# A change to a kernel

A Trainium2 kernel in raw Bass. Each change is traced through the code before it is run; then its result is given, and at the end why.

## The inputs

From the reference program:

~~~python
D_MODEL = 2048
BATCH = 1
SEQ = 128
DEPTH = 1
DEC_BATCH = 1
DEC_SEQ = 256
PAST_LEN = 128
GRID_W = 64
EPS = 1e-6
F32 = jnp.float32
SSD_HEADS = 16
SSD_HEADDIM = 64
SSD_INNER = SSD_HEADS * SSD_HEADDIM
SSD_GROUPS = 4
D_STATE = 64
CONV_W = 5
CHUNK = 128
XBC_DIM = SSD_INNER + 2 * SSD_GROUPS * D_STATE
N_HEADS = 16
KV_HEADS = 4
HEAD_DIM = 64
ATTN_INNER = N_HEADS * HEAD_DIM
KV_INNER = KV_HEADS * HEAD_DIM
Q_BLOCK = 128
ROPE_THETA = 10000.0
POOL_GROUPS = 4
POOL_INNER = 1024
POOL_GROUP_DIM = POOL_INNER // POOL_GROUPS
POOL_WINDOWS = (2, 4, 8, 16)
N_BRANCHES = 3
N_EXPERTS = 16
N_EXPERT_GROUPS = 4
EXPERTS_PER_GROUP = N_EXPERTS // N_EXPERT_GROUPS
TOP_K = 2
D_FF = 512
IN_SPLITS = (SSD_INNER, XBC_DIM, SSD_HEADS, SSD_HEADS, ATTN_INNER, KV_INNER, KV_INNER, POOL_INNER)
D_IN = SSD_INNER + XBC_DIM + 2 * SSD_HEADS + ATTN_INNER + 2 * KV_INNER + POOL_INNER + N_BRANCHES * D_MODEL
kernel_name = 'hybrid_dit_prefix_step'
~~~

The reference program's inputs, by name, type and shape:

~~~text
x_prompt: float32 [1, 128, 2048]
x_sample: float32 [1, 256, 2048]
cache_k: float32 [1, 1, 128, 4, 64]
cache_v: float32 [1, 1, 128, 4, 64]
state_ssd_fwd: float32 [1, 1, 16, 64, 64]
state_ssd_bwd: float32 [1, 1, 16, 64, 64]
c: float32 [1, 2048]
c_ctx: float32 [2048]
w_ada: float32 [1, 2048, 12288]
b_ada: float32 [1, 12288]
norm_mix: float32 [1, 2048]
norm_ffn: float32 [1, 2048]
w_in: float32 [1, 2048, 11296]
conv_w: float32 [1, 5, 1536]
conv_b: float32 [1, 1536]
a_log: float32 [1, 2, 16]
dt_bias: float32 [1, 2, 16]
d_skip: float32 [1, 16]
ssd_norm: float32 [1, 1024]
q_norm: float32 [1, 64]
k_norm: float32 [1, 64]
pool_w: float32 [1, 4, 256, 256]
pool_scale: float32 [1, 1024]
w_ssd_out: float32 [1, 1024, 2048]
w_attn_out: float32 [1, 1024, 2048]
w_pool_out: float32 [1, 1024, 2048]
w_out: float32 [1, 2048, 2048]
w_router: float32 [2048, 16]
b_router: float32 [16]
w_gate_ff: float32 [1, 16, 2048, 512]
w_up_ff: float32 [1, 16, 2048, 512]
w_down_ff: float32 [1, 16, 512, 2048]
norm_final: float32 [2048]
~~~

## The kernel

This version passes the check below. Parts that the changes do not touch are left out, as marked.

~~~python
import contextlib
import concourse.bass as bass
from concourse import mybir
from concourse.bass import ds
import numpy as np
F32 = mybir.dt.float32
F32R = mybir.dt.float32r
I32 = mybir.dt.int32
ACT = mybir.ActivationFunctionType
ALU = mybir.AluOpType
AX = mybir.AxisListType.X
P = 128
D = 2048
KB = D // P
T_CTX, T_LAT, T_PAST = 128, 256, 128
T = T_CTX + T_LAT
# ... lines 17 to 25 left out
TILE = 1024
R = 6
W = 3
LEAD = 2
ADA_BODY = KB // 2
ADA_FIRST, ADA_CHUNKS = 2 * D // 512, 6 * D // 512
ADA_START = [0, 4, 1, 5, 2, 6, 3, 7]
MIX_AT = [27, 28, 30, 31, 36, 38, 40, 42, 52, 53, 55, 57]
SSD_BLOCKS, ATT_BLOCKS, POOL_BLOCKS = 20, 12, 8
# ... lines 35 to 37 left out
class Steps:
    def __init__(self, eng, sem):
        self.eng, self.sem, self.n = eng, sem, 0
    def did(self, ins):
        ins.then_inc(self.sem, 1)
        self.n += 1
    def wait(self):
        self.eng.wait_ge(self.sem, self.n)
    def chain(self, ins):
        self.did(ins)
        self.wait()
# ... lines 49 to 51 left out
    for _ in range(3):
        st.chain(nc.vector.tensor_tensor(t, y, y, ALU.mult))
        st.chain(nc.vector.scalar_tensor_tensor(out=t, in0=t, scalar=-0.5, in1=v, op0=ALU.mult, op1=ALU.mult))
        st.chain(nc.vector.scalar_tensor_tensor(out=y, in0=t, scalar=1.5, in1=y, op0=ALU.add, op1=ALU.mult))
class Net:
    def __init__(self, nc, io):
        self.nc, self.io = nc, io
        self.at = (nc.sbuf_base + 63) // 32 * 32
        self.top = nc.sbuf_usable_end // 32 * 32
        sb = self.keep
# ... lines 62 to 65 left out
        self.mod_a = sb("mod_a", [P, KB, 2], F32)
        self.half_gate = sb("half_gate", [P, KB, 2], F32)
# ... lines 68 to 74 stand in the diff
        self.raw = sb("raw", [P, R, TILE], F32)
        self.whi = sb("whi", [P, W, TILE], F32R)
        self.wlo = sb("wlo", [P, W, TILE], F32R)
        self.arena = self.at
        self.bank = [nc.alloc_psum_tensor(f"bank{i}", [P, 512], F32) for i in range(8)]
        self.landed = [nc.alloc_semaphore(f"tile_landed{i}") for i in range(R)]
# ... lines 81 to 87 left out
        self.tile0 = 0
# ... lines 89 to 95 left out
        self.dense_tiles, self.moe_tiles = io.dense.shape[0] - R, io.moe.shape[0] - R
        merge_kinds = [kind for kind, _ in MERGE_ORDER] * 4
        kinds = ["ada"] * (ADA_FIRST * ADA_BODY) + ["own"] * (2 * (SSD_BLOCKS + ATT_BLOCKS)) + merge_kinds + merge_kinds \
            + ["own"] * (2 * POOL_BLOCKS) + merge_kinds + [kind for kind, _ in OUT_SLOTS]
        assert len(kinds) == self.dense_tiles
        self.own_tiles = [n for n, kind in enumerate(kinds) if kind == "own"]
# ... lines 102 to 104 left out
    def keep(self, name, shape, dt):
        t = self.nc.alloc_sbuf_tensor_at(name, shape, dt, offset=self.at)
# ... lines 107 to 112 stand in the diff
    def steps(self, dve):
        self.dve_steps.eng = dve
        return self.dve_steps
    def sem(self, name):
        return self.nc.alloc_semaphore(name)
    def tile(self, i, body, t):
        return i * body + self.tile0 + t
    def own(self, n):
# ... lines 121 to 123 left out
    def load(self, sp, n):
# ... lines 125 to 129 left out
        elif n >= R:
            sp.wait_ge(self.lo_done, self.own(n - R) + 1)
        src = self.io.dense[self.order[n]] if n < self.dense_tiles else self.io.moe[(n - self.dense_tiles) % self.moe_tiles]
        sp.dma_start(self.raw[:, n % R, :], src).then_inc(self.landed[n % R], 16)
    def wait_landed(self, eng, n):
        eng.wait_ge(self.landed[n % R], 16 * (n // R + 1))
    def split_high(self, act, k):
# ... lines 137 to 140 left out
        self.nc.scalar.activation(self.whi[:, k % W, :], self.raw[:, n % R, :], ACT.Copy).then_inc(self.hi_done, 1)
    def split_low(self, dve, k):
        n = self.place(k)
        dve.wait_ge(self.hi_done, k + 1)
        self.nc.vector.tensor_tensor(self.wlo[:, k % W, :], self.raw[:, n % R, :], self.whi[:, k % W, :].bitcast(F32),
                                     ALU.subtract).then_inc(self.lo_done, 1)
# ... lines 147 to 150 left out
    def pe_tile(self, pe, i, body, t, out, xhi, xlo, k0, blocks, between=None):
        n = self.own(self.tile(i, body, t))
        s = n % W
        pe.wait_ge(self.hi_done, n + 1)
        for kk in range(8):
            k, c = k0 + kk, slice(kk * P, kk * P + P)
            if kk == 6 and between is not None:
                next(between, None)
            self.nc.tensor.matmul(out, self.whi[:, s, c], xhi[:, k, :], start=(k == 0), stop=False)
            self.nc.tensor.matmul(out, self.whi[:, s, c], xlo[:, k, :], start=False, stop=False)
        pe.wait_ge(self.lo_done, n + 1)
        for kk in range(8):
            k, c = k0 + kk, slice(kk * P, kk * P + P)
            last = self.nc.tensor.matmul(out, self.wlo[:, s, c], xhi[:, k, :], start=False, stop=(k == blocks - 1))
        last.then_inc(self.used, 1)
    def tiles_done(self, i, body, t):
        return self.own(self.tile(i, body, t)) + 1
# ... lines 168 to 185 left out
PART_CHUNKS = (ADA_FIRST + 0, ADA_FIRST + 12)
# ... lines 187 to 195 left out
def part_add(N, eng, ops, i, body, n):
    a, kk, g = n // 4, n // 2 % 2, n % 2
    p, k = i + N.ada0, 2 * a + kk
    done = 32 * (p - PART_CHUNKS[0]) + n
# ... lines 200 to 205 left out
    else:
        eng.wait_ge(N.s_part, done - 1)
# ... lines 208 to 217 left out
    N.folded = p + 1
# ... lines 219 to 227 left out
    N.folded = p + 1
# ... lines 229 to 235 left out
def cond_bias(N, dve, p, ch, bank=6, at=0):
# ... lines 237 to 245 left out
def ada_row(N, act, i):
    act.wait_ge(N.ada_used, (i + N.ada0 + 1 - N.by_dve) * ADA_BODY)
    N.nc.scalar.activation(N.ada_rows[:, :], N.bank[7][:, :], ACT.Copy).then_inc(N.ada_sems[0], 1)
# ... lines 249 to 268 left out
    for _ in range(slots):
        yield
class Scan(Side):
    STEPS = 30
    def __init__(self, N):
        self.N = N
        S, keep, sem = N.S, N.keep, N.sem
# ... lines 276 to 279 left out
        after, N.at = N.at, S["xs_at"]
        S["hi"] = self.ohi = keep("ssd_out_hi", [P, 8, T], F32R)
        S["lo"] = self.olo = keep("ssd_out_lo", [P, 8, T], F32R)
        N.at = max(N.at, after)
# ... lines 284 to 295 left out
        N.at = csb_at
        self.dv, self.du, self.ds, self.dq, self.dp, self.dr, self.dsp = [
            keep("dt_" + n, [32, T], F32) for n in ("v", "u", "s", "q", "p", "r", "sp")]
        N.at = S["ptl_at"] = csb_at
        S["v"] = keep("v_heads", [P, 2, T], F32)
        N.at = N.merged_at
# ... lines 302 to 320 left out
    MID, END, NEXT = (1, 2), (127, 128), (2, 1)
    def parts(self, n):
# ... lines 323 to 325 left out
    def sp(self, sp):
        io = self.N.io
# ... lines 328 to 354 left out
    def pe(self, pe):
        N, B, nc = self.N, self.N.bank, self.N.nc
# ... lines 357 to 401 left out
        for n, (g, d) in enumerate(self.steps):
# ... lines 403 to 422 left out
            for hh in range(4):
                y = B[5 + hh // 2][64 * (hh % 2):64 * (hh % 2) + 64, :]
                first, nxt = self.MID[d], self.NEXT[d]
# ... lines 426 to 438 left out
    def act(self, act):
        N, B, A = self.N, self.N.bank, self.N.nc.scalar.activation
# ... lines 441 to 466 left out
        for n, (g, d) in enumerate(self.steps):
# ... lines 468 to 476 left out
            for h in range(4):
                for c in range(NCH):
                    hc = 16 * d + 4 * g + h
                    A(row[:, h, c * P:(c + 1) * P], row[:, h, c * P:(c + 1) * P], ACT.Relu, bias=cstok[:, c, hc:hc + 1],
                      scale=-1.0).then_inc(self.s_d, 1)
# ... lines 482 to 492 left out
        for _ in range(3):
# ... lines 494 to 500 left out
        N, B, V = self.N, self.N.bank, self.N.nc.vector
# ... lines 502 to 520 left out
        st.chain(V.scalar_tensor_tensor(out=dp[:, :], in0=dp[:, :], scalar=1.0, in1=ds_[:, :], op0=ALU.add, op1=ALU.mult))
# ... lines 522 to 593 left out
        for _ in range(3):
# ... lines 595 to 611 left out
def mix_phase(N):
    nc, io, body, chunks, tiles = N.nc, N.io, ADA_BODY, ADA_FIRST, ADA_FIRST * ADA_BODY
    sem = N.sem
# ... lines 615 to 617 left out
    N.cond_sum = N.keep_top("cond_sum", [P, 2], F32)
    xt = N.xt = N.merged
    N.at = N.arena
    S = N.S = {}
# ... lines 622 to 628 left out
    PADW = T + 8
    N.at = S["xs_at"] - 4 * (PADW - 4) * 4
    acc = N.keep("conv_sums", [P, 2, PADW - 4], F32)
    th = N.keep("conv_tanh", [P, 2, PADW - 4], F32)
    N.at = S["q_at"]
    wdh = N.keep("w_dt_hi", [P, KB, P], F32R)
    wdl = N.keep("w_dt_lo", [P, KB, P], F32R)
    N.at = S["btok_at"]
# ... lines 637 to 647 left out
    consts_in, x_in = sem("consts_in"), [sem(f"x_in{b}") for b in range(4)]
# ... lines 649 to 653 left out
    N.ada_sems, N.ada0 = (s_row, s_fold, s_add), chunks
    scan.s_fin = s_fin
    N.evac, N.blk0 = sem("block_evacuated"), blocks
    N.gate_read, N.out_read, N.m0 = sem("gate_bank_read"), sem("out_bank_read"), 0
    B = N.bank
    with nc.Block() as block:
        @block.sync
        def _(sp):
            sp.dma_start(cond[:, :, :], io.cond).then_inc(loaded, 16)
            for n in range(4):
                N.load(sp, n)
            sp.dma_start(N.ident[:, :], io.ident).then_inc(consts_in, 16)
            sp.dma_start(N.gains[:, :, :], io.gains).then_inc(consts_in, 16)
            sp.dma_start(bada[:, :], io.b_ada).then_inc(consts_in, 16)
            for n in range(4, R):
                N.load(sp, n)
            for n in range(R, tiles + R):
                if n in (10, 13, 16, 19):
                    b = (n - 10) // 3
                    sp.dma_start(xt[:, 4 * b:4 * b + 4, :], io.x[:, 4 * b:4 * b + 4, :]).then_inc(x_in[b], 16)
                if n == tiles:
                    sp.dma_start(wdt[:, :, :], io.w_dt).then_inc(s_ld, 16)
                    sp.dma_start(cw[:, :, :], io.conv).then_inc(s_ld, 16)
                N.load(sp, n)
            beside = scan.sp(sp)
            for n in range(tiles + R, tiles + 2 * blocks + R):
                N.load(sp, n)
                next(beside, None)
            for _ in beside:
                pass
            sp.wait_ge(s_ld, 32)
        @block.gpsimd
        def _(pool):
            nc.gpsimd.memset(cst[:, :, :], 0.0).then_inc(s_zero, 1)
            nc.gpsimd.memset(N.ones[:, :], 1.0).then_inc(s_zero, 1)
            nc.gpsimd.memset(wdh[:, :, :].bitcast(F32), 0.0).then_inc(s_pads, 1)
            nc.gpsimd.memset(wdl[:, :, :].bitcast(F32), 0.0).then_inc(s_pads, 1)
            nc.gpsimd.memset(pad[:, :, :], 0.0).then_inc(s_pads, 1)
        @block.scalar
        def _(act):
# ... lines 694 to 727 left out
            def evacuate(b):
                act.wait_ge(N.used, 2 * b + 2)
                out = B[b % 2][:, 0:T]
                if b < zb:
                    act.wait_ge(s_conv, b + 1)
                    A(pad[:, b % 2, 2:2 + T_CTX], out[:, 0:T_CTX], ACT.Copy)
                    A(pad[:, b % 2, 6 + T_CTX:6 + T], out[:, T_CTX:T], ACT.Copy).then_inc(N.evac, 1)
                elif b < zb + 8:
# ... lines 736 to 738 left out
                    A(q[:, 6 + j % 2, :], out, ACT.Tanh, scale=0.5).then_inc(s_zt, 1)
                    A(z[:, j, :], out, ACT.Copy).then_inc(N.evac, 1)
                else:
# ... lines 742 to 746 left out
                    A(q[:, j, :] if j < 8 else kf[:, j - 8, 0:T] if j < 10 else v[:, j - 10, :], out, ACT.Copy).then_inc(N.evac, 1)
            for s in range(2 * blocks):
                N.act_hi(act, 0, 0, tiles + s)
                if s == 0:
                    A(wdh[:, :, 0:32], wdt[:, :, :], ACT.Copy).then_inc(s_dhi, 1)
                if s % 2 == 0 and s:
                    evacuate(s // 2 - 1)
                if s % 2 == 1 and 5 <= s < 2 * zb + 5:
                    b = (s - 5) // 2
                    act.wait_ge(s_conv, b + 3)
                    A(th[:, b % 2, :], acc[:, b % 2, :], ACT.Tanh, scale=0.5).then_inc(s_xtanh, 1)
# ... lines 758 to 762 left out
        def _(dve):
# ... lines 764 to 791 left out
            def mix_low(k):
                dve.wait_ge(s_mhi, 2 * k + 2)
                for g, (a, b) in enumerate(SEG):
                    V.scalar_tensor_tensor(out=N.hlo[:, k, a:b], in0=tmp[:, k % 4, a:b], scalar=N.mods[:, k, g:g + 1],
                                           in1=N.hhi[:, k, a:b].bitcast(F32), op0=ALU.add, op1=ALU.subtract).then_inc(s_mlo, 1)
# ... lines 797 to 816 left out
            for s in range(2 * blocks):
                N.dve_lo(dve, 0, 0, tiles + s)
                if s == 1:
                    dve.wait_ge(s_dhi, 1)
                    V.tensor_tensor(wdl[:, :, 0:32], wdt[:, :, :], wdh[:, :, 0:32].bitcast(F32), ALU.subtract).then_inc(s_dlo, 1)
# ... lines 822 to 852 left out
        def _(pe):
# ... lines 854 to 875 left out
            for s in range(2 * blocks):
# ... lines 877 to 882 left out
                N.pe_tile(pe, 0, 0, tiles + s, B[s // 2 % 2][:, 0:T], N.hhi, N.hlo, 8 * (s % 2), KB)
                if s == 6:
                    pe.wait_ge(s_dlo, 1)
                    for k in range(KB):
                        nc.tensor.matmul(B[7][:, 0:T], wdh[:, k, :], N.hhi[:, k, :], start=(k == 0), stop=False)
                        nc.tensor.matmul(B[7][:, 0:T], wdh[:, k, :], N.hlo[:, k, :], start=False, stop=False)
                        last = nc.tensor.matmul(B[7][:, 0:T], wdl[:, k, :], N.hhi[:, k, :], start=False, stop=(k == KB - 1))
# ... lines 890 to 892 left out
                pass
    N.tile0 += tiles + 2 * blocks
# ... lines 895 to 901 stand in the diff
    mt = None if first else N.keep("merge_tmp_" + name, [P, T], F32)
    iters = MERGE_TILES // 12
    slots = [(i, t, kind, o) for i in range(iters) for t, (kind, o) in enumerate(MERGE_ORDER)]
    side = side or Side()
    gate_bank, out_bank = N.bank[0][:, 0:T], N.bank[1][:, 0:T]
    with nc.Block() as block:
        @block.sync
        def _(sp):
            beside = side.sp(sp)
            for n in range(N.tile0 - lead, N.tile0 + iters * body):
                N.load(sp, n + R)
                next(beside, None)
            for _ in beside:
                pass
        @block.gpsimd
        def _(pool):
            side.pool(pool)
            if parts == "pool":
                for i in range(iters):
                    if i:
                        pool.wait_ge(N.ada_sems[1], N.ada0 + i)
                    for n in range(4 * ADA_BODY):
                        part_add(N, pool, nc.gpsimd, i, body, n)
        @block.scalar
        def _(act):
            beside = side.act(act)
            for s in range(lead):
                N.act_hi(act, 0, 0, s - lead)
                if s % 2 == 1:
                    side.evacuate(act, s // 2, N.tiles_done(0, 0, s - lead))
                next(beside, None)
            for i, t, kind, o in slots:
                if kind == "ada":
                    continue
                N.act_hi(act, i, body, t)
                if o % 3 == 2:
                    m = i * 4 + o // 3
                    act.wait_ge(N.out_read, N.m0 + m + 1)
                    act.wait_ge(N.used, N.own(N.tile(i, body, t)))
# ... lines 941 to 946 stand in the diff
                pass
        @block.vector
        def _(dve):
            st = N.steps(dve)
            beside = side.dve(dve, st)
            def merge(i, t, o):
                m = i * 4 + o // 3
                dve.wait_ge(N.gate_read, N.m0 + m + 2)
                dve.wait_ge(N.used, N.tiles_done(i, body, t))
                acc = N.merged[:, m, :]
                nc.vector.scalar_tensor_tensor(out=acc if first else mt[:, :], in0=gt[:, :], scalar=1.0, in1=out_bank,
# ... lines 958 to 964 stand in the diff
                    for n in range(4 * ADA_BODY):
                        part_add(N, dve, nc.vector, i, body, n)
                        yield
            adding = condition() if parts == "dve" else iter(())
            for s in range(lead):
                N.dve_lo(dve, 0, 0, s - lead)
                next(beside, None)
            for _ in range(PART_STEPS[2]):
                next(adding, None)
            for i, t, kind, o in slots:
                if kind == "ada":
                    continue
                N.dve_lo(dve, i, body, t)
# ... lines 978 to 983 stand in the diff
                    ada_add(N, dve, i - 1)
                for _ in range(PART_STEPS[o % 3]):
                    next(adding, None)
            merge(*before)
            ada_add(N, dve, iters - 1)
            for _ in beside:
                pass
        @block.tensor
        def _(pe):
            beside = side.pe(pe)
            def fold(i):
                if not parts:
                    ada_fold(N, pe, i)
                else:
                    part_fold(N, pe, i + N.ada0)
            def middle(i, o):
                if side.steps(12 * i + o) == 2:
                    next(beside, None)
                if o == 1 and i > 0:
                    side.fold_free(pe)
                    fold(i - 1)
                yield
            for s in range(lead):
                if s % 2 == 0:
                    pe.wait_ge(N.evac, N.blk0 + s // 2 + 1)
                N.pe_tile(pe, 0, 0, s - lead, N.bank[s // 2 % 2][:, 0:T], N.hhi, N.hlo, 8 * (s % 2), KB)
                next(beside, None)
            for i, t, kind, o in slots:
                if kind == "ada":
                    if not parts:
                        ada_product(N, pe, i, N.tile(i, body, t), o)
                    continue
                m = i * 4 + o // 3
                if lead and m == 0 and o % 3 != 1:
                    pe.wait_ge(N.evac, N.blk0 + lead // 2 + (1 if o == 0 else 2))
                between = middle(i, o)
                if o % 3 == 0:
                    pe.wait_ge(N.gate_read, N.m0 + m + 1)
                if o % 3 == 2:
                    pe.wait_ge(N.out_read, N.m0 + m + 1)
                    N.pe_tile(pe, i, body, t, out_bank, ohi, olo, 0, 8, between)
                else:
                    N.pe_tile(pe, i, body, t, gate_bank, N.hhi, N.hlo, 8 * (o % 3), KB, between)
                next(beside, None)
            for _ in beside:
                pass
            fold(iters - 1)
# ... lines 1031 to 1035 left out
class Attention(Side):
    def __init__(self, N):
        self.N = N
        S, keep, sem = N.S, N.keep, N.sem
        self.q, self.kf, self.v = S["q"], S["kf"], S["v"]
        N.at = S["ptl_at"]
        self.ptl = keep("probs_t_lat", [P, 2, 3, T_LAT], F32)
        end, N.at = N.at, S["ptl_at"] + 2 * T * 4
        self.sq = keep("head_squares", [P, 2, T], F32)
        N.at = max(N.at, end)
        self.vt = keep("v_tok", [P, 4, 256], F32)
        N.at = N.arena
        at = N.at
        self.sel = keep("head_sel", [P, 10, 32], F32)
        self.selt = keep("head_sel_t", [32, 10, P], F32)
        end, N.at = N.at, at
        self.pr = keep("probs", [P, 4, T], F32)
        N.at = max(N.at, end)
        self.cos, self.sin = keep("rope_cos", [P, T_LAT], F32), keep("rope_sin", [P, T_LAT], F32)
        self.rot = keep("rope_swap", [P, P], F32)
        self.qkg = keep("qk_gain", [P, 2], F32)
        self.ptc = keep("probs_t_ctx", [P, 2, T_CTX], F32)
        self.mx, self.nmx, self.sm, self.rc = [keep("softmax_" + n, [P, 4], F32) for n in ("max", "bias", "sum", "rec")]
        assert N.at + 4 * T <= S["xs_at"]
        self.s_ld, self.s_sq, self.s_sqs, self.s_rs, self.s_bc, self.s_nrm, self.s_rot, self.s_rope, self.s_vT, self.s_v, \
            self.s_out = [sem("at_" + n) for n in ("loads", "sq", "sqs", "rs", "bc", "nrm", "rot", "rope", "vT", "v", "out")]
        self.s_sc, self.s_mx, self.s_nmx, self.s_exp, self.s_rc, self.s_p, self.s_pt, self.s_pte, self.s_pv, self.s_o = [
            sem("at_" + n) for n in ("scores", "max", "bias", "exp", "rec", "probs", "probsT", "probsT_read", "pv", "o")]
        self.units, self.turned = [(j, t) for j in range(8) for t in range(3)], 0
# ... lines 1065 to 1070 left out
    def sp(self, sp):
        io = self.N.io
# ... lines 1073 to 1076 left out
        for _ in range(26):
            yield
        sp.wait_ge(self.s_nrm, 20)
        sp.dma_start(io.kout, self.kf[:, :, 0:T_CTX]).then_inc(self.s_out, 16)
        sp.wait_ge(self.s_v, 2)
        sp.dma_start(io.vout, self.vt[:, 0, :]).then_inc(self.s_out, 16)
        for _ in range(20):
# ... lines 1084 to 1087 left out
        N, B, mm, units = self.N, self.N.bank, self.N.nc.tensor.matmul, self.units
# ... lines 1089 to 1159 left out
        N, B, A, units = self.N, self.N.bank, self.N.nc.scalar.activation, self.units
# ... lines 1161 to 1170 left out
        for _ in range(12):
# ... lines 1172 to 1198 left out
    def dve(self, dve, st):
        N, B, V, units = self.N, self.N.bank, self.N.nc.vector, self.units
        U = len(units)
        for _ in range(11):
# ... lines 1203 to 1211 left out
        for i in range(7):
            if i < 5:
                for b in (2 * i, 2 * i + 1):
                    dve.wait_ge(self.s_bc, b + 1)
                    for (lo, hi) in SEG:
                        V.scalar_tensor_tensor(out=self.x(b, lo, hi), in0=self.x(b, lo, hi), scalar=self.qkg[:, b // 8:b // 8 + 1],
                                               in1=B[2 + b % 2][:, lo:hi], op0=ALU.mult, op1=ALU.mult).then_inc(self.s_nrm, 1)
# ... lines 1219 to 1251 left out
class HeadsSplit(Side):
    def __init__(self, N):
        self.N = N
        N.at = N.arena
        self.s_hi, self.s_lo = N.sem("heads_hi"), N.sem("heads_lo")
    def act(self, act):
        S = self.N.S
        for j in range(8):
            self.N.nc.scalar.activation(S["hi"][:, j, :], S["q"][:, j, :], ACT.Copy).then_inc(self.s_hi, 1)
        yield
    def dve(self, dve, st):
        S = self.N.S
        for j in range(8):
            dve.wait_ge(self.s_hi, j + 1)
            self.N.nc.vector.tensor_tensor(S["lo"][:, j, :], S["q"][:, j, :], S["hi"][:, j, :].bitcast(F32), ALU.subtract)\
                .then_inc(self.s_lo, 1)
        yield
    def pe(self, pe):
        yield
        pe.wait_ge(self.s_lo, 8)
class Pooling(Side):
    SUMS, PRODUCTS, HIGH, LOW = (4, 8, 12, 16), (7, 11, 15, 18), (8, 12, 16, 19), (9, 13, 17, 19)
    STEPS = 20
    def __init__(self, N):
        self.N = N
        N.at = N.arena
        S = N.S = {}
        keep = N.keep
        S["hi"] = self.ohi = keep("pool_out_hi", [P, 8, T], F32R)
        S["lo"] = self.olo = keep("pool_out_lo", [P, 8, T], F32R)
        self.width = 8 + T_CTX + 8 + T_LAT + 8
        self.at = (8, 8 + T_CTX + 8)
        self.pad = keep("pool_padded", [P, 2, 2, self.width], F32)
        self.sums = keep("pool_sums", [P, 2, 2, self.width], F32)
        self.inv = keep("pool_inv_count", [P, 4, T], F32)
        self.pw = keep("pool_w_sb", [P, 8, 256], F32)
        self.psc = keep("pool_scale_sb", [P, 8], F32)
        self.dif = keep("pool_diff", [P, 2, 2, T], F32)
        self.s_ld, self.s_dif, self.s_mm, self.s_hi, self.s_lo, self.s_zero = [
            N.sem("po_" + n) for n in ("loads", "diff", "mm", "hi", "lo", "zero")]
    def bank(self, i, e):
        return self.N.bank[2 + 2 * (i % 2) + e][:, 0:T]
    def sp(self, sp):
        io = self.N.io
# ... lines 1296 to 1301 left out
    def evacuate(self, act, b, done):
        N, (i, j) = self.N, divmod(b, 2)
# ... lines 1304 to 1307 left out
        act.wait_ge(N.used, done)
        for (lo, hi), o in zip(SEG, self.at):
            last = N.nc.scalar.activation(self.pad[:, i % 2, j, o:o + hi - lo], N.bank[b % 2][:, lo:hi], ACT.Copy)
        last.then_inc(N.evac, 1)
    def act(self, act):
        for u in range(self.STEPS):
            if u in self.HIGH:
# ... lines 1315 to 1318 left out
                for e in range(2):
                    act.wait_ge(self.s_mm, 2 * i + e + 1)
                    self.N.nc.scalar.activation(self.ohi[:, 2 * g + e, :], self.bank(i, e), ACT.Copy,
                                                scale=self.psc[:, 2 * g + e:2 * g + e + 1]).then_inc(self.s_hi, 1)
            yield
    def dve(self, dve, st):
        V, N = self.N.nc.vector, self.N
        def pooled(i):
# ... lines 1327 to 1341 left out
            for (lo, hi), o in zip(SEG, self.at):
                V.tensor_tensor(self.dif[:, i % 2, :, lo:hi], self.dif[:, i % 2, :, lo:hi], pad[:, :, o:o + hi - lo],
                                ALU.subtract).then_inc(self.s_dif, 1)
        def low(i):
            for e in range(2):
                b = 2 * POOL_ORDER[i] + e
                dve.wait_ge(self.s_hi, 2 * i + e + 1)
                V.scalar_tensor_tensor(out=self.olo[:, b, :], in0=self.bank(i, e), scalar=self.psc[:, b:b + 1],
                                       in1=self.ohi[:, b, :].bitcast(F32), op0=ALU.mult, op1=ALU.subtract).then_inc(self.s_lo, 1)
# ... lines 1351 to 1357 left out
    def pe(self, pe):
        for u in range(self.STEPS):
            if u in self.PRODUCTS:
# ... lines 1361 to 1365 left out
                if i >= 2:
                    pe.wait_ge(self.s_lo, 2 * i - 2)
# ... lines 1368 to 1370 left out
                                                       self.dif[:, i % 2, k, :], start=(k == 0), stop=(k == 1))
                    last.then_inc(self.s_mm, 1)
# ... lines 1373 to 1401 stand in the diff
    vi, vj = v.unsqueeze(2).to_broadcast(shape), v.unsqueeze(3).to_broadcast(shape)
    st.did(nc.vector.tensor_tensor(ahead, vi, vj, ALU.is_gt))
    st.chain(nc.vector.tensor_tensor(after, vi, vj, ALU.is_ge))
    st.chain(nc.vector.tensor_tensor(after, after, ahead, ALU.subtract))
    st.chain(nc.vector.tensor_tensor(after, after, before.unsqueeze(1).to_broadcast(shape), ALU.mult))
# ... lines 1407 to 1421 left out
class Experts:
    def __init__(self, N):
        sb, sem = N.keep, N.sem
        N.at, kept_top, N.top = N.arena, N.top, N.nc.sbuf_usable_end // 32 * 32
        N.gate_w = sb("half_gate_weights", [P, NCH, NE], F32)
        N.slot = sb("slot_in_group", [P, NCH, NG], F32)
        N.most = sb("most_in_group", [P, 1], I32)
        N.iota = sb("slot_numbers", [P, P], F32)
# ... lines 1430 to 1436 left out
        after, N.at = N.at, pick_at
        self.turn = sb("ident_and_w_router", [P, KB, P + NE], F32)
        assert N.at <= place_at
        N.at = place_at
        self.lgp = sb("logit_parts", [P, NCH * NE, KB], F32)
        self.xsq = sb("x_squares_out", [P, 2, T], F32)
        self.acc = sb("x_squares_sum", [P, T], F32)
        assert N.at <= after
        N.at = place_at
        self.row3 = sb("cond_row_last", [P, 512], F32)
        N.at = place_at + NCH * NE * KB * 4
        self.row2 = sb("cond_row_before", [P, 512], F32)
        at = N.at = after
# ... lines 1450 to 1456 left out
        after, N.at = N.at, at
        self.y = sb("y_normed", [P, KB, T], F32)
        self.sq = sb("y_squares", [P, 4, T], F32)
        self.diag = sb("root_diagonal", [P, NCH, P], F32)
        self.nv, self.ny, self.nt = [sb("y_root_" + n, [P, NCH], F32) for n in ("v", "y", "t")]
# ... lines 1462 to 1469 stand in the diff
        self.before = sb("index_before", [P, 4, 4], F32)
        self.tri = sb("tri_upto", [P, P], F32)
# ... lines 1472 to 1480 left out
        assert N.at <= kept_top
        N.at, N.top = after, kept_top
        names = ("picked", "place_tr", "place", "weights", "weights_sb", "steps", "gathered", "pair", "gated", "tanh",
                 "silu", "act", "act_tr", "act_hi", "act_lo", "y_hi", "y_lo", "scattered", "x_added", "gate_now",
                 "squares", "sums", "y", "y_stored", "diagonal", "root")
# ... lines 1486 to 1492 stand in the diff
    cond = {a: N.tile0 + OUT_SLOTS.index(("ada", a)) for a in range(iters * ADA_BODY)}
    ada0, rows0 = N.ada0, N.ada0 - N.by_dve
# ... lines 1495 to 1500 stand in the diff
    units = [(q, c) for q in range(KB // 2) for c in range(NCH)]
    ring = ((2, 3, 4), (5, 6, 0))
    flat = io.scratch.rearrange("a c -> (a c)")[0:2 * KB * P]
    two = lambda b: b.rearrange("p (a f) -> p a f", a=2)
    scale = N.mods[:, 4 * KB:5 * KB, :]
    shift = N.mods[:, 3 * KB:4 * KB, :]
    def seg(c):
        return 0 if c * P < T_CTX else 1
# ... lines 1509 to 1514 stand in the diff
                    sp.dma_start(E.turn[:, :, P:P + NE], io.w_router[:, :, 0:NE]).then_inc(s_ld, 16)
                    for dst, src in ((E.br[:, :], io.b_router), (E.before[:, :, :], io.before), (E.tri[:, :], io.tri[:, 0, :]),
                                     (N.iota[:, :], io.iota)):
                        sp.dma_start(dst, src).then_inc(s_ld, 16)
                if s == 4:
                    sp.wait_ge(s_rows, 1)
                    sp.dma_start(flat.rearrange("(q f) -> q f", f=P), E.rows[:, :]).then_inc(s_st, 16)
                if s == 7:
                    sp.wait_ge(s_st, 16)
# ... lines 1524 to 1529 stand in the diff
        def _(pool):
            nc.gpsimd.memset(E.shift[:, :, :, P:P + NE], 0.0).then_inc(s_zero, 1)
        @block.scalar
        def _(act):
            A = nc.scalar.activation
            def of_block(m):
                act.wait_ge(s_x, 4 + 2 * (m + 1))
                if m >= 2:
                    act.wait_ge(s_acc, max(1, m - 2))
# ... lines 1539 to 1544 stand in the diff
                if s == 1:
                    act.wait_ge(s_bt, 1)
                    A(E.rows[:, :], B[5][0:32, 0:P], ACT.Copy).then_inc(s_rows, 1)
# ... lines 1548 to 1550 left out
                if s == 3:
                    A(E.turn[:, :, 0:P], N.ident[:, :].unsqueeze(1).to_broadcast([P, KB, P]), ACT.Copy).then_inc(s_turn, 1)
                if s == 17:
                    act.wait_ge(s_cs, 1)
                    act.wait_ge(s_zero, 1)
                    A(E.shift[:, :, 0, P:P + NE], two(B[5][:, 0:2 * NE]), ACT.Copy).then_inc(s_cl, 1)
                if s == OUT_BETWEEN[-1] + 2:
                    act.wait_ge(N.ada_used, (rows0 + 1) * ADA_BODY)
                    A(N.ada_rows[:, :], B[7][:, :], ACT.Copy).then_inc(N.ada_sems[0], 1)
            of_block(KB - 1)
            act.wait_ge(N.used, N.own(own[OUT_OWN - 1]) + 1)
            for n, (q, c) in enumerate(units):
                if n == GAP_UNITS[ADA_BODY - 1] + 2:
                    act.wait_ge(N.ada_used, (rows0 + 2) * ADA_BODY)
                    act.wait_ge(N.ada_sems[1], ada0 + 1)
                    A(N.ada_rows[:, :], B[7][:, :], ACT.Copy).then_inc(N.ada_sems[0], 1)
                act.wait_ge(s_h, n + 1)
                A(N.hhi[:, 2 * q:2 * q + 2, c * P:(c + 1) * P], E.h[:, n % 4, :, 0:P], ACT.Copy).then_inc(s_hh, 1)
# ... lines 1569 to 1571 left out
            A(E.ex[:, :], E.lt[:, :], ACT.Exp, scale=-1.0).then_inc(s_ex, 1)
            act.wait_ge(N.ada_used, (rows0 + 3) * ADA_BODY)
            A(E.row2[:, :], B[7][:, :], ACT.Copy).then_inc(N.ada_sems[0], 1)
        @block.vector
        def _(dve):
# ... lines 1577 to 1579 left out
            V.scalar_tensor_tensor(out=N.mod_a[:, :, :], in0=scale, scalar=1.0,
                                   in1=N.gains[:, 1, :].unsqueeze(2).to_broadcast([P, KB, 2]), op0=ALU.add, op1=ALU.mult)\
                .then_inc(s_mod, 1)
            def of_block(m):
                dve.wait_ge(s_sq, m + 1)
                if m >= 2:
                    dve.wait_ge(s_acc, m - 1)
# ... lines 1587 to 1598 stand in the diff
                if s % 2 == 0 and s:
                    of_block(s // 2 - 1)
# ... lines 1601 to 1615 left out
            def low(n):
                q, c = units[n]
                dve.wait_ge(s_hh, n + 1)
                V.tensor_tensor(N.hlo[:, 2 * q:2 * q + 2, c * P:(c + 1) * P], E.h[:, n % 4, :, 0:P],
                                N.hhi[:, 2 * q:2 * q + 2, c * P:(c + 1) * P].bitcast(F32), ALU.subtract).then_inc(s_hl, 1)
# ... lines 1621 to 1631 left out
            before, bi, sc, ex, wt, rk, sel, gs, gr, gb = E.before, E.bi, E.sc, E.ex, E.wt, E.rk, E.sel, E.gs, E.gr, E.gb
# ... lines 1633 to 1661 left out
        @block.tensor
        def _(pe):
            mm = nc.tensor.matmul
            for s in range(OUT_OWN):
                if s % 2 == 0:
# ... lines 1667 to 1673 stand in the diff
                    nc.tensor.transpose(B[5][0:32, 0:P], shift.rearrange("p k g -> p (k g)"), N.ident[:, :]).then_inc(s_bt, 1)
                if s == 14:
# ... lines 1676 to 1716 left out
    N.top = nc.sbuf_usable_end // 32 * 32
# ... lines 1718 to 1724 left out
def expert_rounds(N, E):
    nc, B, body = N.nc, N.bank, NG // 2 * len(FF_ORDER)
    A, V = nc.scalar.activation, nc.vector
    first = N.tile0
# ... lines 1729 to 1736 left out
    with nc.Block() as block:
        @block.sync
        def _(sp):
            most = []
            def run(r):
                g0 = NG * r
                N.tile0 = first + 2 * body * r
                for n in range(N.tile0 if r else first + R - GAP_PICK, N.tile0 + R):
                    N.load(sp, n)
                for n in range(N.tile0 + R, N.tile0 + 2 * body):
                    N.load(sp, n)
                if r == 0:
                    most.append(sp.value_load(N.most[0:1, 0:1], min_val=0, max_val=T))
                for lo, hi in ((0, 4), (4, 8), (8, 12), (12, 14), (14, 16)):
                    sp.wait_ge(E.s_y, KB * r + hi)
                    sp.dma_start(N.io.y[:, lo:hi, :], E.y[:, lo:hi, :]).then_inc(E.s_out, 16)
                sp.wait_ge(E.s_out, 80 * (r + 1))
            rounds(sp, most, run)
        @block.scalar
        def _(act):
            most = []
            def run(r):
                g0 = NG * r
                N.tile0 = first + 2 * body * r
                def pair_in(n, k, bank):
                    act.wait_ge(E.s_ga, n + (k + 1))
                    A(E.pair[:, k, :, :, :].rearrange("p h g s -> p (h g s)"), B[bank][:, :], ACT.Copy).then_inc(E.s_pr, 1)
                def scale_block(n, m):
                    act.wait_ge(E.s_sc, n + (m + 1))
                    for g, (lo, hi) in enumerate(SEG):
                        A(B[6][:, lo:hi], B[6][:, lo:hi], ACT.Copy, scale=N.mods[:, 5 * KB + m, g:g + 1]).then_inc(E.s_gt, 1)
                def out_high(i, last_tile, c):
                    act.wait_ge(N.used, N.tiles_done(i, body, last_tile))
                    A(E.yhi[:, c * 512:(c + 1) * 512], B[2 + c][:, :], ACT.Copy).then_inc(E.s_yh, 1)
                def group(i, half):
                    for t in range(GL):
# ... lines 1773 to 1776 left out
                        for j in range(4):
                            if t == GATE_END[j] + 2:
                                act.wait_ge(N.used, N.tiles_done(i, body, half * GL + GATE_END[j]))
                                act.wait_ge(E.s_si, i * 8 + ((g0 + half) * 4 + j + 1))
                                A(E.th[:, :], B[(0, 7)[j % 2]][:, :], ACT.Tanh, scale=0.5).then_inc(E.s_th, 1)
                            if t == ACT_TR[j]:
                                act.wait_ge(E.s_at, i * 8 + ((g0 + half) * 4 + j + 1))
                                A(E.ahi[j % 2][:, :], B[6][:, :], ACT.Copy).then_inc(E.s_ah, 1)
# ... lines 1785 to 1792 left out
                if r == 0:
                    act.wait_ge(N.ada_used, rows_all * ADA_BODY)
                    A(E.row3[:, :], B[7][:, :], ACT.Copy).then_inc(N.ada_sems[0], 1)
                for g in range(NG):
                    act.wait_ge(E.s_ptr, NG * r + g + 1)
                    A(E.place[:, g + 1, :], B[g][:, 0:T], ACT.Copy).then_inc(E.s_pl, 1)
# ... lines 1799 to 1807 left out
                for m in range(KB):
# ... lines 1809 to 1813 left out
                    A(E.sq[:, m % 4, :], N.merged[:, m, :], ACT.Square).then_inc(E.s_sq, 1)
# ... lines 1815 to 1818 left out
        def _(dve):
            most = []
            def run(r):
# ... lines 1822 to 1839 left out
                def out_low(n, c):
                    dve.wait_ge(E.s_yh, n + (c + 1))
                    V.tensor_tensor(E.ylo[:, c * 512:(c + 1) * 512], B[2 + c][:, :], E.yhi[:, c * 512:(c + 1) * 512].bitcast(F32),
                                    ALU.subtract).then_inc(E.s_yl, 1)
# ... lines 1844 to 2045 left out
    N.tile0 = first + 2 * body * NCH
def build(nc, io):
    N = Net(nc, io)
    mix_phase(N)
    attention = Attention(N)
    N.parts = N.keep_top("cond_parts", [P, 2, 2, 512], F32)
# ... lines 2052 to 2062 stand in the diff
    return w.reshape(k // 1024, 8, P, n // P, P).transpose(3, 0, 2, 1, 4).reshape(n // P, k // 1024, P, TILE)
def blocks_b(w):
    k, n = w.shape
# ... lines 2066 to 2070 left out
def lay_out(a):
# ... lines 2072 to 2080 left out
    def beside(order, own, chunk):
        n = sum(kind == "own" for kind, _ in order)
        own = own.reshape(-1, n, P, TILE)
# ... lines 2084 to 2116 left out
        for lo, hi in SEG:
            t, n_tok = np.arange(hi - lo), hi - lo
            pool_inv[g, lo:hi] = 1.0 / (np.clip(t + w - w // 2, 0, n_tok) - np.clip(t - w // 2, 0, n_tok))
    n = dict(
        w_router=np.concatenate([a["w_router"], np.zeros((D, P - NE), f)], axis=1).reshape(KB, P, P).transpose(1, 0, 2),
        b_router=np.broadcast_to(a["b_router"], (P, NE)), iota=np.broadcast_to(np.arange(P, dtype=f), (P, P)),
        before=np.broadcast_to(np.tri(4, k=-1, dtype=f), (P, 4, 4)),
# ... lines 2124 to 2152 left out
    for n, shape in OUTPUTS:
# ... lines 2154 to 2157 left out
    y, k, v, st = [np.asarray(res["out_" + n]) for n, _shape in OUTPUTS]
    y = y.transpose(2, 1, 0).reshape(1, T, D)
    k = k.transpose(2, 1, 0).reshape(1, 1, T_CTX, KV, HD)
    st = st.reshape(2, HD, 2, 2, 4, HD).transpose(3, 2, 0, 4, 5, 1).reshape(2, 1, 1, SSD_H, HD, HD)
    return (np.ascontiguousarray(y[:, :T_CTX]), np.ascontiguousarray(y[:, T_CTX:]), np.ascontiguousarray(k),
            v.reshape(1, 1, T_CTX, KV, HD), np.ascontiguousarray(st[0]), np.ascontiguousarray(st[1]))
~~~

## The check

Each version is built for the chip and then run in the instruction-level simulator with its race detector on. The run must end, and the outputs must be finite and agree with the reference within bounds. A version can fail by a data race, a semaphore race, a deadlock, NaN or inf, wrong values, a read of memory that it has not written, or a refusal by the build. The simulator fills memory that was never written with NaN and refuses most reads of bytes that still belong to an earlier tile. The race detector takes semaphore waits and drains, with what follows from them, as order. Queue order serves between TensorE's matmuls and transposes, except in the row-tile case below; on another engine it does not order a compute instruction's write after an earlier compute instruction's read, whatever the distance. It also counts as data races, when nothing orders them, two engines on one PSUM bank and 32-partition quadrant, reads included; two matmuls from different row tiles of one tiling mode into one bank and quadrant; and two Pool instructions in which different Q7 cores both read or both write the same 16 partitions, the cores being counted from each operand's start partition. A wait on an engine's compute instruction covers its earlier compute instructions. Most reads of SBUF or PSUM bytes last written under another tensor's name are refused, padding included.

## Change 1, to the kernel above

~~~diff
--- before.py
+++ after.py
@@ -68,7 +68,9 @@
         self.rstd = sb("rstd", [P, T], F32)
         self.rs_v = sb("rs_v", [P, T], F32)
         self.rs_t = sb("rs_t", [P, T], F32)
+        self.hhi_at = self.at
         self.hhi = sb("hhi", [P, KB, T], F32R)
+        self.hlo_at = self.at
         self.hlo = sb("hlo", [P, KB, T], F32R)
         self.merged_at = self.at
         self.merged = sb("merged", [P, KB, T], F32)
@@ -107,6 +109,8 @@
         self.at += (int(np.prod(shape[1:])) * 4 + 31) // 32 * 32
         assert self.at <= self.top, (name, self.at - self.top)
         return t
+    def alias(self, name, shape, dt, at):
+        return self.nc.alloc_sbuf_tensor_at(name, shape, dt, offset=at)
     def keep_top(self, name, shape, dt):
         self.top -= (int(np.prod(shape[1:])) * 4 + 31) // 32 * 32
         return self.nc.alloc_sbuf_tensor_at(name, shape, dt, offset=self.top)
@@ -895,7 +899,23 @@
     nc.clear_and_free_semaphores([loaded, s_tanh, s_padded, s_zero, s_sumsel, consts_in, *x_in, s_sq, s_sqsum, s_t, s_mhi, s_mlo,
                                   s_ld, s_pads, s_dhi, s_dlo, s_dt, s_conv, s_fin, s_xtanh, s_zt])
     nc.all_engine_barrier()
-def merge_phase(N, ohi, olo, first, name, side=None, lead=0, parts=None):
+class MergedSplit:
+    def __init__(self, N):
+        self.N, self.merged = N, N.merged
+        self.hi = N.alias("merged_hi", [P, KB, T], F32R, N.arena + SPLIT_AT)
+        self.lo = N.alias("merged_lo", [P, KB, T], F32R, N.merged_at)
+        N.at = max(N.at, N.arena + SPLIT_AT + KB * T * 4)
+        self.s_done, self.s_hi, self.s_lo = [N.sem("merged_" + n) for n in ("done", "high", "low")]
+    def high(self, act, m):
+        act.wait_ge(self.s_done, m + 1)
+        self.N.nc.scalar.activation(self.hi[:, m, :], self.merged[:, m, :], ACT.Copy, scale=0.5).then_inc(self.s_hi, 1)
+    def low(self, dve, m):
+        dve.wait_ge(self.s_hi, m + 1)
+        self.N.nc.vector.scalar_tensor_tensor(out=self.lo[:, m, :], in0=self.merged[:, m, :], scalar=0.5,
+                                              in1=self.hi[:, m, :].bitcast(F32), op0=ALU.mult, op1=ALU.subtract)\
+            .then_inc(self.s_lo, 1)
+SPLIT_AT = 36288
+def merge_phase(N, ohi, olo, first, name, side=None, lead=0, parts=None, split=None):
     nc, body = N.nc, len(MERGE_ORDER)
     N.tile0 += lead
     gt = N.keep("gate_tanh_" + name, [P, T], F32)
@@ -941,6 +961,8 @@
                     nc.scalar.activation(gt[:, :], gate_bank, ACT.Tanh, scale=0.5).then_inc(N.gate_read, 1)
                 if t == MERGE_ADA_END + 1 and not parts:
                     ada_row(N, act, i)
+                if split and o % 3 == 1 and i * 4 + o // 3:
+                    split.high(act, i * 4 + o // 3 - 1)
                 for _ in range(side.steps(12 * i + o)):
                     next(beside, None)
             for _ in beside:
@@ -958,7 +980,11 @@
                                                op0=ALU.add, op1=ALU.mult).then_inc(N.out_read, 1)
                 if not first:
                     dve.wait_ge(N.out_read, N.m0 + m + 2)
-                    st.chain(nc.vector.tensor_tensor(acc, acc, mt[:, :], ALU.add))
+                    add = nc.vector.tensor_tensor(acc, acc, mt[:, :], ALU.add)
+                    if split:
+                        add.then_inc(split.s_done, 1)
+                    else:
+                        st.chain(add)
             before = None
             def condition():
                 for i in range(iters):
@@ -978,6 +1004,8 @@
                 if before:
                     merge(*before)
                 before = (i, t, o) if o % 3 == 2 else None
+                if split and before and i * 4 + o // 3:
+                    split.low(dve, i * 4 + o // 3 - 1)
                 for _ in range(side.steps(12 * i + o)):
                     next(beside, None)
                 if o == 1 and i > 0:
@@ -1373,29 +1401,6 @@
             if u == self.STEPS - 1:
                 pe.wait_ge(self.s_lo, 2 * NG)
             yield
-def split_merged_phase(N):
-    nc = N.nc
-    s_hi, s_lo, x_in = N.sem("merged_hi"), N.sem("merged_lo"), N.sem("x_again")
-    with nc.Block() as block:
-        @block.scalar
-        def _(act):
-            for b in range(4):
-                nc.scalar.activation(N.hhi[:, 4 * b:4 * b + 4, :], N.merged[:, 4 * b:4 * b + 4, :], ACT.Copy, scale=0.5)\
-                    .then_inc(s_hi, 1)
-        @block.vector
-        def _(dve):
-            for b in range(4):
-                q = slice(4 * b, 4 * b + 4)
-                dve.wait_ge(s_hi, b + 1)
-                nc.vector.scalar_tensor_tensor(out=N.hlo[:, q, :], in0=N.merged[:, q, :], scalar=0.5,
-                                               in1=N.hhi[:, q, :].bitcast(F32), op0=ALU.mult, op1=ALU.subtract)\
-                    .then_inc(s_lo, 1)
-        @block.sync
-        def _(sp):
-            for b in range(4):
-                sp.wait_ge(s_lo, b + 1)
-                sp.dma_start(N.merged[:, 4 * b:4 * b + 4, :], N.io.x[:, 4 * b:4 * b + 4, :]).then_inc(x_in, 16)
-            sp.wait_ge(x_in, 64)
 def rank_steps(st, nc, v, ahead, after, before, rank):
     q = v.shape[1]
     shape = [P, q, 4, 4]
@@ -1462,8 +1467,9 @@
         assert N.at <= after
         N.at = at
         self.shift = sb("shift_rows", [P, 2, KB, P + NE], F32)
-        self.u = sb("x_scaled", [P, KB, T], F32)
-        assert N.at <= kept_top
+        self.u = N.alias("x_scaled", [P, KB, T], F32, N.hlo_at)
+        assert N.at <= N.arena + SPLIT_AT
+        N.at = N.arena + SPLIT_AT + KB * T * 4
         self.h = sb("h_by_token", [P, 4, 2, P + NE], F32)
         self.rows = sb("shift_turned", [32, P], F32)
         self.br = sb("b_router_sb", [P, NE], F32)
@@ -1486,7 +1492,7 @@
         (self.s_pick, self.s_ptr, self.s_pl, self.s_w, self.s_ws, self.st_sem, self.s_ga, self.s_pr, self.s_gt, self.s_th,
          self.s_si, self.s_act, self.s_at, self.s_ah, self.s_al, self.s_yh, self.s_yl, self.s_sc, self.s_x,
          self.s_gc, self.s_sq, self.s_sum, self.s_y, self.s_out, self.s_diag, self.s_root) = [sem("ff_" + n) for n in names]
-def out_phase(N, E):
+def out_phase(N, E, split):
     nc, io, xt, B, sem = N.nc, N.io, N.merged, N.bank, N.sem
     iters = KB // 4
     own = {s: N.tile0 + OUT_SLOTS.index(("own", s)) for s in range(OUT_OWN)}
@@ -1495,6 +1501,7 @@
     s_x, s_sq, s_u, s_acc, s_sum, s_mod = [sem("out_" + n) for n in ("x", "squares", "scaled", "acc", "sums", "mod_a")]
     s_ld, s_bt, s_rows, s_st, s_shift, s_zero, s_turn = [
         sem("out_" + n) for n in ("loads", "shift_tr", "shift_rows", "shift_stored", "shift_here", "zero", "turn")]
+    s_in = sem("out_x_in")
     s_cp, s_cs, s_cl = [sem("out_" + n) for n in ("const_parts", "const_sums", "const")]
     s_mm, s_h, s_hh, s_hl, s_lg = [sem("out_" + n) for n in ("turned", "h", "h_hi", "h_lo", "logit_parts")]
     s_lt, s_ex, s_gb, s_cu = [sem("out_" + n) for n in ("logits", "exp", "best", "cumsum")]
@@ -1509,6 +1516,8 @@
     with nc.Block() as block:
         @block.sync
         def _(sp):
+            for b in range(4):
+                sp.dma_start(xt[:, 4 * b:4 * b + 4, :], io.x[:, 4 * b:4 * b + 4, :]).then_inc(s_in, 16)
             for s in range(len(OUT_SLOTS) - GAP_PICK):
                 N.load(sp, N.tile0 + s + R)
                 if s == 1:
@@ -1524,6 +1533,7 @@
                     for g in range(2):
                         sp.dma_start(E.shift[:, g, :, 0:P],
                                      flat.rearrange("(k g f) -> g k f", g=2, f=P)[g].partition_broadcast(P)).then_inc(s_shift, 16)
+            sp.wait_ge(s_in, 64)
             sp.wait_ge(s_shift, 32)
             sp.wait_ge(s_ld, 80)
         @block.gpsimd
@@ -1539,6 +1549,7 @@
                 A(E.xsq[:, m % 2, :], xt[:, m, :], ACT.Square).then_inc(s_sq, 1)
                 for g, (lo, hi) in enumerate(SEG):
                     A(E.u[:, m, lo:hi], xt[:, m, lo:hi], ACT.Copy, scale=N.mod_a[:, m, g:g + 1]).then_inc(s_u, 1)
+            split.high(act, KB - 1)
             for s in range(OUT_OWN):
                 if s + LEAD < OUT_OWN:
                     N.split_high(act, N.own(own[s]) + LEAD)
@@ -1587,12 +1598,15 @@
                 if m >= 1:
                     V.tensor_tensor(E.acc[:, :], E.xsq[:, 0, :] if m == 1 else E.acc[:, :], E.xsq[:, m % 2, :], ALU.add)\
                         .then_inc(s_acc, 1)
+            split.low(dve, KB - 1)
             for s in range(OUT_OWN):
                 if s + LEAD < OUT_OWN:
                     N.split_low(dve, N.own(own[s]) + LEAD)
                 if s % 2 == 1:
                     m = s // 2
                     dve.wait_ge(N.used, N.own(own[s]) + 1)
+                    if m % 4 == 0:
+                        dve.wait_ge(s_in, 16 * (m // 4 + 1))
                     for g, (lo, hi) in enumerate(SEG):
                         V.scalar_tensor_tensor(out=xt[:, m, lo:hi], in0=B[m % 2][:, lo:hi], scalar=N.mods[:, 2 * KB + m, g:g + 1],
                                                in1=xt[:, m, lo:hi], op0=ALU.mult, op1=ALU.add).then_inc(s_x, 1)
@@ -1667,7 +1681,9 @@
                     pe.wait_ge(s_x, s + 2)
                 if s == OUT_BETWEEN[-1] + 4:
                     cond_fold(N, pe, ada0)
-                N.pe_tile(pe, 0, 0, own[s] - N.tile0, B[s // 2 % 2][:, 0:T], N.hhi, N.hlo, 8 * (s % 2), KB)
+                if s < 2:
+                    pe.wait_ge(split.s_lo, KB // 2 * (s + 1))
+                N.pe_tile(pe, 0, 0, own[s] - N.tile0, B[s // 2 % 2][:, 0:T], split.hi, split.lo, 8 * (s % 2), KB)
                 if s in OUT_BETWEEN:
                     ada_product(N, pe, 0, cond[OUT_BETWEEN.index(s)], OUT_BETWEEN.index(s))
                 if s == 0:
@@ -2052,11 +2068,13 @@
     merge_phase(N, N.S["hi"], N.S["lo"], True, "ssd", attention, parts="dve")
     merge_phase(N, N.S["hi"], N.S["lo"], False, "attn", HeadsSplit(N), parts="dve")
     pooling = Pooling(N)
-    merge_phase(N, N.S["hi"], N.S["lo"], False, "pool", pooling, 2 * POOL_BLOCKS, parts="dve")
+    split = MergedSplit(N)
+    merge_phase(N, N.S["hi"], N.S["lo"], False, "pool", pooling, 2 * POOL_BLOCKS, parts="dve", split=split)
     N.at = N.arena
-    split_merged_phase(N)
+    N.merged = N.alias("x_again", [P, KB, T], F32, N.hhi_at)
+    N.hhi = N.alias("h2_hi", [P, KB, T], F32R, N.merged_at)
     E = Experts(N)
-    out_phase(N, E)
+    out_phase(N, E, split)
     expert_rounds(N, E)
 def blocks_a(w):
     k, n = w.shape
~~~

### Trace

1. The diff, hunk by hunk.
 - `Net.__init__` records `hhi_at` and `hlo_at`; `alias` allocates at a given offset.
 - `MergedSplit` adds `merged_hi` at arena+36288, `merged_lo` at `merged_at`, and semaphores `s_done`, `s_hi`, `s_lo`.
 - `merge_phase` takes `split`. ACT calls `split.high`, DVE calls `split.low`, and the final add increments `s_done` instead of `st.chain`.
 - `split_merged_phase` is removed.
 - `Experts` puts `x_scaled` at `hlo_at` and moves `h` to arena+36288+24576.
 - `out_phase` loads x by four DMAs on `s_in`, has ACT and DVE finish block 15 of the split, and has PE read `split.hi` and `split.lo`.
 - `build` makes `N.merged` = `x_again` at `hhi_at` and `N.hhi` = `h2_hi` at `merged_at`.

2. Does `merged_hi` overwrite live pooling data? Offsets from the arena: hi and lo 0–24576, pad to 31104, sums to 37632, inverse counts to 43776, weights to 51968, scale to 52000, dif to 58144. `merged_hi` spans 36288–60864, so it covers the end of sums and all of the later ones. The first write is `split.high(act, 0)` at block 1, o%3 == 1, after `act.wait_ge(self.s_done, 1)`. That increment is DVE's add of block 0, which follows `dve.wait_ge(N.used, ...)` for the first out tile. PE issues the matmuls on `ohi`/`olo` in that tile once the pooling generator's last step has passed `pe.wait_ge(self.s_lo, 2 * NG)`; the step schedule is in `Side.steps`, which is left out. `s_lo` at 8 follows every `s_hi`, and that follows every `s_mm`, so the reads of dif, weights and scale are behind it; DVE's own reads of sums precede its add. Closed on that chain.

3. `gate_tanh_pool` and `merge_tmp_pool` go to N.at = arena+60864, 1536 bytes each, so they do not meet `merged_hi`. The whole arena's size cannot be formed from the printed lines; `keep` asserts it.

4. The add lost its chain. Is `mt` rewritten by the next merge while the add still reads it? VectorE queue order would not serve. At block m, o%3 == 2, DVE runs `split.low(dve, m-1)`, which waits `s_hi >= m`. ACT's `high(m-1)` waits `s_done >= m`, which is the add of m-1. Merge m, with its write of `mt`, comes in the next slot. For m=1: add 0, `s_done`=1, `s_hi`=1, low(0), then merge(1). For m=8: `s_done`=8, `s_hi`=8, low(7), merge(8). For m=15: low(14) precedes the final `merge(*before)`. Closed by the `s_hi` wait.

5. `low` reads merged[:, m] and writes `merged_lo[:, m]` over the same bytes, elementwise at equal offsets. ACT's read of that block is complete under the `s_hi` wait, and the block was last written as `merged`, the name read. `merged_lo` is afterwards read only under its own name. Operands are SBUF on ACT and DVE, with shapes [P, 384].

6. Is there a cycle of waits? ACT at (m,1) waits for DVE's merge(m-1), run at DVE's (m,0). That needs PE's tile (m-1,2), the gate tanh ACT issued at (m-1,2), and splits ACT issued no later than (m,0). DVE at (m,2) waits on ACT's (m,1). All dependencies run backwards, so no cycle appears. At the end, `high(15)` and `low(15)` run at the start of `out_phase`, with `s_done`=16 already reached.

7. PE in `out_phase`: s=0 waits `s_lo >= 8` and reads blocks 0–7; s=1 waits 16 and reads 8–15. Later tiles follow those waits. Each `low` follows its `high`, so the hi operand is covered too.

8. `h2_hi` lies on `merged_lo`. ACT first writes it after `act.wait_ge(N.used, N.own(own[OUT_OWN - 1]) + 1)`, so PE's reads of `split.lo` are complete. `x_scaled` lies on `hlo`. `low(n)` writes hlo[2q:2q+2, c] after `s_hh`, which follows `s_h`, so PE's product from the matching u block would have been consumed; the PE lines reading u are left out. Readers of `N.hlo` later see bytes written as `hlo`.

9. The x load. The removed phase waited only for the sum: `sp.wait_ge(x_in, 64)`. The new code issues `sp.dma_start(xt[:, 4 * b:4 * b + 4, :], ...).then_inc(s_in, 16)` for b = 0..3, back to back on SP, with no wait between them. Four DMAs are therefore in flight on one semaphore. The bytes were hhi's, and its PE readers belong to the block of `merge_phase`, whose closing lines are left out.

10. Who waits on `s_in`? DVE at odd s, m = s//2: `if m % 4 == 0: dve.wait_ge(s_in, 16 * (m // 4 + 1))`. At s=1, m=0 the threshold is 16; at m=4 it is 32; at m=8, 48; at m=12, 64. Does 16 mean that DMA 0 has landed? The Trainium skill's page on DMA states that a DMA's 16 is made of increments from engines that finish independently, that completion is not FIFO per issuing engine, and that two DMAs in flight on one semaphore let a wait pass before the earlier one has fully landed. Each of these transfers has 128 partitions, so 16 engines each add one. A count of 16 can be 12 from DMA 0 and 4 from DMA 1, and 32 or 48 can mix likewise. Only 64 is unambiguous.

11. Does another line close this? At m = 0 `dve.wait_ge(N.used, ...)` orders PE tiles, not SP's x loads. SP's `sp.wait_ge(s_in, 64)` comes after its loop and passes nothing to DVE before m=0. `split.low(15)` has no link to `s_in`. In `mix_phase` the same four loads have separate semaphores, `x_in[b]`, whereas here there is one. Nothing closes it at m = 0: the wait at 16 can be met by different DMAs' increments.

12. The consequence for data: `scalar_tensor_tensor(... in1=xt[:, m, lo:hi] ...)` could read a block not fully landed. In a given simulation the data may arrive in time, yet the ambiguous wait stands on every schedule, since SP issues all four at once.

13. Weighing: the arena overlap, the `mt` reuse and the aliases close by named waits, apart from left-out lines. The shared `s_in` with partial thresholds does not close. It is a semaphore race at the first x block in `out_phase`; the unordered read of x is the same fault seen through the data, and the wait is met first. Forecast: the run will be reported for a semaphore race on `s_in`.

Verdict before the run: it fails with a semaphore race (chance of passing: 6 in 100).

### Result

The version failed with a semaphore race.

~~~text
SemaphoreRace: DVE (I-13348) waits for semaphore $229 out_x_in >= 16, which can be met by SP (I-12935) (incremented it to 16) and also by SP (I-12938) (incremented it to 64): on hardware the wait may pass after either.
~~~

## Trying a fix

Steps 9 and 10 found it: I-13348 is DVE's m = 0 wait for 16 on out_x_in, while I-12935 to I-12938, the four x loads, raise that semaphore together to 64. Only the full 64 is unambiguous, so one wait for it before the first read needs no further semaphore.

~~~diff
--- before.py
+++ after.py
@@ -1606,6 +1606,6 @@
                     m = s // 2
                     dve.wait_ge(N.used, N.own(own[s]) + 1)
-                    if m % 4 == 0:
-                        dve.wait_ge(s_in, 16 * (m // 4 + 1))
+                    if m == 0:
+                        dve.wait_ge(s_in, 64)
                     for g, (lo, hi) in enumerate(SEG):
                         V.scalar_tensor_tensor(out=xt[:, m, lo:hi], in0=B[m % 2][:, lo:hi], scalar=N.mods[:, 2 * KB + m, g:g + 1],
~~~

The wait for 64 needs every increment of all four loads, and DVE's queue puts all later blocks behind it. SP issues the loads before any other work of the block, with no wait, so no cycle arises. No bytes or semaphores are added. ACT reads x only after `s_x`. The remaining risk is a second fault behind this one, in the aliases `x_scaled`, `h2_hi` and `x_again`, whose readers partly stand in left-out lines. Chance of passing: 85 in 100.

The patched version passed the check.

The pass confirms that one wait for 64 removes the race, with the loads, their increments and the aliases unchanged. The patched version was not run on a chip. The patch cures the fault but adds more order than needed: blocks 0 to 3 now also wait for the three later loads, so the staged start at m = 4, 8 and 12 is given up. One semaphore per load, as `x_in[b]` in `mix_phase`, would keep it.

## Why change 1 failed

The deciding rule is the one that step 10 takes from the Trainium skill's page on DMA: a partial total over several loads in flight does not show which of them has landed. Before the change, `split_merged_phase` waited for the full sum, `sp.wait_ge(x_in, 64)`, before `out_phase` began.

A run on a chip could read stale x: the page reports stale partitions on trn2 in one test program with this form. This kernel on a chip is not run.

The trace in hindsight. The forecast was right, and step 10 decided it. The checker's message confirms the wait at m = 0; the later partial thresholds were not named. The offsets in step 2 recount: sums end at 37632, dif at 58144, and `merged_hi` spans 36288 to 60864.

Step 2 rested on the left-out `Side.steps`, step 3 on an arena total that cannot be formed, step 8 on left-out PE lines, and step 9 on the left-out closing lines of `merge_phase`. The patched version keeps those overlaps and aliases and passed, which settles them for the simulator. No second fault showed; the unordered read of x in step 12 is the same one, and the wait for the full sum orders it.

To carry over. When a change lets a consumer start after part of a series of loads, check whether several of those loads are issued on the one semaphore with no wait between them; where they are, a count short of all of them does not by itself show that any particular one has landed.
